# A change to a kernel

A Trainium2 kernel in Tile. Each change is traced through the code before it is run; then its result is given, and at the end why.

## The inputs

From the reference program:

~~~python
D_MODEL = 2048
BATCH = 1
SEQ = 256
DEPTH = 2
HEAD_DIM = 128
N_HEADS = D_MODEL // HEAD_DIM
N_HEADS_FOX = N_HEADS // 2
N_HEADS_DIL = N_HEADS - N_HEADS_FOX
DILATED_PATTERNS = ((128, 1), (512, 4), (2048, 16))
N_HEADS_NSA = N_HEADS
N_KV_NSA = 4
CMP_BLOCK = 32
CMP_STRIDE = 16
SLC_BLOCK = 64
N_SELECT = 16
WINDOW_NSA = 512
Q_BLOCK = 128
NSA_Q_BLOCK = 32
ROPE_THETA = 500000.0
ROPE_DIM = HEAD_DIM // 4
D_FF = 4 * D_MODEL
EPS = 1e-6
NEG = -1e30
FORCED_SCORE = 1e9
SCALE = HEAD_DIM ** -0.5
N_EVEN = (DEPTH + 1) // 2
N_ODD = DEPTH // 2
FOX_W = N_HEADS_FOX * HEAD_DIM
DIL_W = N_HEADS_DIL * HEAD_DIM
EVEN_IN = 4 * FOX_W + N_HEADS_FOX + 3 * DIL_W
Q_NSA_W = N_HEADS_NSA * HEAD_DIM
KV_NSA_W = N_KV_NSA * HEAD_DIM
ODD_IN = Q_NSA_W + 6 * KV_NSA_W + 3 * N_HEADS_NSA
kernel_name = 'hybrid_fox_dilated_nsa_trunk'
_drawn_inputs = setup_inputs
def setup_inputs(seed: int = 0) -> dict:
    key = jax.random.key(seed)
    keys = iter(jax.random.split(key, 40))
    def nrm(shape, scale):
        return jax.random.normal(next(keys), shape, jnp.float32) * scale
    def gain(shape):
        return 1.0 + 0.02 * jax.random.normal(next(keys), shape, jnp.float32)
    D = D_MODEL
    return {
        'x': nrm((BATCH, SEQ, D), 1.0),
        'ln_mix_g': gain((DEPTH, D)),
        'ln_mlp_g': gain((DEPTH, D)),
        'w_mlp_up': nrm((DEPTH, D, D_FF), D ** -0.5),
        'w_mlp_down': nrm((DEPTH, D_FF, D), D_FF ** -0.5),
        'even_w_in': nrm((N_EVEN, D, EVEN_IN), D ** -0.5),
        'even_b_f': nrm((N_EVEN, N_HEADS_FOX), 0.1),
        'even_w_out': nrm((N_EVEN, FOX_W + DIL_W, D), (FOX_W + DIL_W) ** -0.5),
        'even_g_q_fox': gain((N_EVEN, HEAD_DIM)),
        'even_g_k_fox': gain((N_EVEN, HEAD_DIM)),
        'even_g_q_dil': gain((N_EVEN, HEAD_DIM)),
        'even_g_k_dil': gain((N_EVEN, HEAD_DIM)),
        'odd_w_in': nrm((N_ODD, D, ODD_IN), D ** -0.5),
        'odd_w_out': nrm((N_ODD, Q_NSA_W, D), Q_NSA_W ** -0.5),
        'odd_phi_k_pe': nrm((N_ODD, CMP_BLOCK, HEAD_DIM), 0.1),
        'odd_phi_k_w1': nrm((N_ODD, CMP_BLOCK * HEAD_DIM, HEAD_DIM), (CMP_BLOCK * HEAD_DIM) ** -0.5),
        'odd_phi_k_w2': nrm((N_ODD, HEAD_DIM, HEAD_DIM), HEAD_DIM ** -0.5),
        'odd_phi_v_pe': nrm((N_ODD, CMP_BLOCK, HEAD_DIM), 0.1),
        'odd_phi_v_w1': nrm((N_ODD, CMP_BLOCK * HEAD_DIM, HEAD_DIM), (CMP_BLOCK * HEAD_DIM) ** -0.5),
        'odd_phi_v_w2': nrm((N_ODD, HEAD_DIM, HEAD_DIM), HEAD_DIM ** -0.5),
        'odd_g_q': gain((N_ODD, HEAD_DIM)),
        'odd_g_kc': gain((N_ODD, HEAD_DIM)),
        'odd_g_ks': gain((N_ODD, HEAD_DIM)),
        'odd_g_kw': gain((N_ODD, HEAD_DIM)),
    }
def setup_inputs(seed=0):
    import zlib
    import numpy as np
    out = dict(_drawn_inputs(seed))
    spreads = {}
    factors = {'ln_mix_g': 5.054,
     'even_b_f': 4.992,
     'even_g_q_fox': 8.0,
     'even_g_k_fox': 8.0,
     'even_g_q_dil': 8.0,
     'even_g_k_dil': 8.0,
     'odd_phi_k_pe': 8.0,
     'odd_phi_v_pe': 7.899,
     'odd_g_q': 8.0,
     'odd_g_kc': 8.0,
     'odd_g_ks': 8.0,
     'odd_g_kw': 8.0}
    for name, (base, spread) in spreads.items():
        noise = np.random.default_rng([zlib.crc32(name.encode()), seed]).standard_normal(out[name].shape)
        drawn = base * np.exp(spread * noise) if base else spread * noise
        out[name] = jnp.asarray(drawn.astype(out[name].dtype))
    for name, factor in factors.items():
        out[name] = (out[name] * factor).astype(out[name].dtype)
    return out
~~~

## The kernel

This version passes the check below. Parts that the changes do not touch are left out, as marked.

~~~python
import math
from contextlib import ExitStack
import numpy as np
import concourse.bass as bass
import concourse.tile as tile
from concourse import mybir
from concourse._compat import with_exitstack
F32 = mybir.dt.float32
F32R = mybir.dt.float32r
AF = mybir.ActivationFunctionType
ALU = mybir.AluOpType
AX = mybir.AxisListType
S = 256
D = 2048
DFF = 8192
HD = 128
KT = D // 128
NT = KT // 2
ROOM = 2
NB = D // 512
EPS = 1e-6
NEG = -1e30
SCALE = HD ** -0.5
NCMP = 15
ROPE = 32
FOX_W = 1024
class Layout:
    def __init__(self, items):
        self.at, n = {}, 0
        for name, w in items:
            self.at[name] = (n, w)
            n += w
        self.width = n
    def __call__(self, t, name):
        a, w = self.at[name]
        return t[:, a:a + w]
ROPED = ("qd", "kd", "oq", "oks", "okw", "okc")
VEC = Layout(
# ... lines 39 to 41 left out
ROWS = Layout([("row_" + n, ROPE) for n in ROPED] + [("swp_" + n, ROPE) for n in ROPED])
CON = Layout([("mask", 384), ("lc", 384), ("mc", 2 * NCMP), ("m01", 2 * NCMP)])
ROT = Layout([("cos", 2 * ROPE), ("sin", 2 * ROPE), ("cosc", ROPE), ("sinc", ROPE), ("triu", 256)])
def constants():
    c = {CON: np.zeros((128, CON.width), np.float32), ROT: np.zeros((128, ROT.width), np.float32)}
    def put(name, a):
        for lay in c:
            if name in lay.at:
                at, w = lay.at[name]
                c[lay][:a.shape[0], at:at + w] = a
    inv = (1.0 / (np.float32(500000.0) ** (np.arange(0, ROPE, 2, dtype=np.float32) / np.float32(ROPE)))).astype(np.float32)
    def tables(pos):
        ang = pos.astype(np.float32)[:, None] * inv
        cs, sn = np.cos(ang).astype(np.float32), np.sin(ang).astype(np.float32)
        return np.concatenate([cs, cs], 1), np.concatenate([-sn, sn], 1)
# ... lines 57 to 59 left out
    a, b = tables(np.tile(np.arange(NCMP) * 16 + 31, 4))
# ... lines 61 to 66 left out
    def lc(dist):
        n = ((dist >= 0) & (dist <= 128)).astype(int)
        n += (dist >= 0) & (dist % 4 == 0) & (dist // 4 <= 128)
        n += (dist >= 0) & (dist % 16 == 0) & (dist // 16 <= 128)
        return np.where(n > 0, np.log(np.maximum(n, 1)), NEG).astype(np.float32)
# ... lines 72 to 78 left out
class Task:
    def __init__(self, gen):
        self.gen, self.ready, self.when, self.kind, self.done = gen, 0, None, None, False
class Background:
    APART = {"s": 4, "t": 3, "o": 5, "d": 3}
    def __init__(self):
        self.tasks, self.t, self.last = [], 0, {}
    def spawn(self, gen, delay=2):
        task = Task(gen)
        task.ready = self.t + delay
        self.tasks.append(task)
        return task
    def step(self, task):
        try:
            wait = next(task.gen)
            wait, task.kind = wait if isinstance(wait, tuple) else (wait, None)
            task.ready, task.when = (self.t, wait) if callable(wait) else (self.t + wait, None)
        except StopIteration:
            task.done = True
            self.tasks.remove(task)
    def slot(self, room=1):
        self.t += 1
        for task in sorted(self.tasks, key=lambda x: x.ready):
            k = task.kind
            if (room and task.ready <= self.t and (task.when is None or task.when())
                    and (k is None or self.last.get(k, -99) + self.APART[k] <= self.t)):
                if k:
                    self.last[k] = self.t
                self.step(task)
                room -= 1
    def need(self, *tasks):
        while any(not x.done for x in tasks):
            self.slot()
@with_exitstack
def trunk_kernel(ctx: ExitStack, tc: tile.TileContext, x, w_up, w_down, even_w_in, even_w_out,
                 odd_w_in, odd_w_out, k_w1, k_w2, v_w1, v_w2, vec, rows, con, rot_in, ident_in, out):
    nc = tc.nc
    pool = ctx.enter_context(tc.tile_pool(name="sb", bufs=1))
    psum = ctx.enter_context(tc.tile_pool(name="ps", bufs=1, space=bass.MemoryType.PSUM))
    ctx.enter_context(tc.manual_schedule())
    def sb(name, shape, dt=F32):
        return pool.tile(shape, dt, name=name)
    bank = [psum.tile([128, 512], F32, name=f"bank{i}") for i in range(8)]
# ... lines 122 to 127 left out
    NRAW, NHL = 3, 4
# ... lines 129 to 131 left out
    T = [sb(f"t{i}", [128, 1024]) for i in range(10)]
    SQ = [sb(f"sq{i}", [128, 512]) for i in range(2)]
    NHT = 8
    WARM = 2
    SM = [sb(f"sm{i}", [128, 384]) for i in range(NHT)]
# ... lines 137 to 145 left out
    def load_x(a, b):
        nc.sync.dma_start(xs[:, :, a * 128:b * 128], xv[:, :, a * 128:b * 128])
    def load_tables():
        nc.scalar.dma_start(T[8][:, :ROWS.width], rows)
        nc.scalar.dma_start(T[9][:, :ROT.width], rot_in)
        nc.scalar.dma_start(cons, con)
# ... lines 152 to 159 left out
    def chunk(pieces):
        chunks.append(pieces)
        return len(chunks) - 1
    def weight_chunk(w, k0, nk, segs):
        width = sum(n for _, n in segs)
        pieces, at = [], 0
        for c0, n in segs:
            src = w[k0 * 128:(k0 + nk) * 128, c0:c0 + n].rearrange("(k p) c -> p k c", p=128)
            pieces.append((nk, width, at, n, src))
            at += n
        return chunk(pieces)
    X_WITH = {(0, 0): (0, 2), (0, 1): (2, 4), (1, 0): (4, 8), (2, 0): (8, 12), (2, 1): (12, 16)}
    def load(c):
        r = raw[c % NRAW]
        for k0 in range(2 if c <= 2 else 1):
            if (c, k0) in X_WITH:
                load_x(*X_WITH[c, k0])
            for nk, width, at, n, src in chunks[c]:
                dst = r[:, :nk * width].rearrange("p (k c) -> p k c", k=nk)[:, :, at:at + n]
                ks = slice(k0, k0 + 1) if c <= 2 else slice(0, nk)
                nc.sync.dma_start(dst[:, ks], src[:, ks])
    def split(u):
        c, off, cols, gen, _ = units[u]
        r = raw[c % NRAW][:, off:off + cols]
        h, lo = wh[u % NHL][:, :cols], wl[u % NHL][:, :cols]
        for i in (range(0, cols, 512) if u == 0 else (None,)):
            at = slice(i, i + 512) if u == 0 else slice(0, cols)
            nc.scalar.activation(h[:, at], r[:, at], AF.Copy)
            if u:
                yield
            nc.vector.tensor_tensor(lo[:, at], r[:, at], h[:, at], ALU.subtract)
        left[c] -= 1
    left = []
    def run():
# ... lines 194 to 197 left out
        def loads():
            nonlocal loaded
            while loaded < len(chunks) and (loaded < NRAW or left[loaded - NRAW] == 0):
                load(loaded)
                loaded += 1
        def ahead(u):
            return split(u) if u < len(units) and units[u][4] else iter(())
        loads()
        first = norms[0].tasks[0]
        for u in range(NHL - 1):
            if not first.done:
                bg.step(first)
            for _ in ahead(u):
                pass
            loads()
        load_tables()
        for u, (c, _, _, gen, is_split) in enumerate(units):
            rest = ahead(u + NHL - 1)
            next(rest, None)
            for _ in gen(u):
                bg.slot(2 if u < NT else ROOM)
                next(rest, None)
            for _ in rest:
                pass
            if not is_split:
                left[c] -= 1
            loads()
    def a_units(w, segs, lhs, kts, evac, banks, pre=None, nk=4):
# ... lines 226 to 228 left out
        for i0 in range(0, len(kts), nk):
            group = kts[i0:i0 + nk]
            assert group == list(range(group[0], group[0] + nk))
            ci = weight_chunk(w, group[0], nk, segs)
            step = per if ci else 1
            for j0 in range(0, nk, step):
                ks = group[j0:j0 + step]
                def gen(u, ks=ks, per=step, first=(i0 + j0 == 0), last=(i0 + j0 + step >= len(kts))):
# ... lines 237 to 243 left out
                    if first or last:
                        for hf in range(2):
                            o = bks[hf]
                            for n, k in enumerate(ks):
                                st = first and n == 0
                                nc.tensor.matmul(o, lhs(k, 0, hf), h[:, n], start=st, stop=False)
                                nc.tensor.matmul(o, lhs(k, 0, hf), lo[:, n], start=False, stop=False)
                                nc.tensor.matmul(o, lhs(k, 1, hf), h[:, n], start=False,
                                                 stop=last and n == len(ks) - 1)
                                if n < len(ks) - 1:
                                    yield
                            if last:
                                evac(hf, o)
                            yield
                    else:
                        for n, k in enumerate(ks):
                            for i, (part, w_) in enumerate(((0, h), (0, lo), (1, h))):
                                for hf in range(2):
                                    nc.tensor.matmul(bks[hf], lhs(k, part, hf), w_[:, n], start=False, stop=False)
                                    if 2 * i + hf in (2, 5):
                                        yield
                units.append((ci, j0 * width, step * width, gen, True))
    def wide_units(w, segs, lhs, evac, banks, pre):
        for i0 in range(0, KT, 2):
            ci = weight_chunk(w, i0, 2, segs)
            for k in (i0, i0 + 1):
                def gen(u, k=k):
                    pre([k])
                    h, lo = wh[u % NHL], wl[u % NHL]
                    for cb in range(2):
                        at = slice(cb * 512, cb * 512 + 512)
                        for hf in range(2):
                            o = banks[2 * cb + hf]
                            nc.tensor.matmul(o, lhs(k, 0, hf), h[:, at], start=k == 0, stop=False)
                            nc.tensor.matmul(o, lhs(k, 0, hf), lo[:, at], start=False, stop=False)
                            nc.tensor.matmul(o, lhs(k, 1, hf), h[:, at], start=False, stop=k == KT - 1)
                            if k == KT - 1:
                                evac(cb, hf, o)
                            yield
                units.append((ci, (k - i0) * 1024, 1024, gen, True))
    def t_units(w, c0, m, rhs, evac, pre):
        ci = weight_chunk(w, 0, KT, [(c0, m)])
        def gen(u):
# ... lines 287 to 290 left out
            for k in range(KT):
                nc.tensor.matmul(o, h[:, k], rhs(k), start=k == 0, stop=False)
                nc.tensor.matmul(o[:, :S], lo[:, k], rhs(k)[:, :S], start=False, stop=k == KT - 1)
                if k % 4 == 3 and k < KT - 1:
                    yield
            a, b = T[8][:m, 0:S], T[8][:m, S:2 * S]
            nc.scalar.activation(a, o[:, S:], AF.Copy)
            nc.vector.tensor_tensor(b, o[:, :S], a, ALU.add)
            def turn():
                t = rotate("tp", bank[3:5])
                for hf in range(2):
                    nc.tensor.transpose(t[:, hf * m:(hf + 1) * m], b[:, hf * 128:(hf + 1) * 128], ident[:m, :m])
                for hf in range(2):
                    evac(hf, t[:, hf * m:(hf + 1) * m])
                yield 2
# ... lines 306 to 308 left out
    turned = []
    def blocks(dst, src):
        nc.vector.transpose(dst.rearrange("p (q j i) -> p q j i", q=4, j=4), src.rearrange("p (j q i) -> p q j i", j=4, q=4))
    def across(dst, src, a):
        for q in range(4):
            nc.sync.dma_start(dst[32 * q:32 * q + 32].rearrange("i (s a c) -> i s a c", a=4, c=128)[:, :, a],
                              src[32 * a:32 * a + 32].rearrange("i (s q c) -> i s q c", q=4, c=128)[:, :, q])
    class Norm:
        def __init__(self, name, gain):
            self.gain = gain
            self.ss = sb("ss_" + name, [128, 2, NB])
            self.r = sb("r_" + name, [128, 6])
            self.r2 = sb("r2_" + name, [128, 2])
            self.tasks = {}
            self.rtask = None
        def square(self, n, hf):
            nc.scalar.activation(SQ[hf], xs[:, hf, n * 512:(n + 1) * 512], AF.Square,
                                 accum_out=self.ss[:, hf, n:n + 1])
        def stats(self):
            r = self.r
            nc.vector.tensor_reduce(r[:, 2:4], self.ss, AX.X, ALU.add)
            nc.vector.tensor_scalar(r[:, 2:4], r[:, 2:4], 1.0 / D, EPS, op0=ALU.mult, op1=ALU.add)
            nc.gpsimd.tensor_tensor(r[:, 0:2], r[:, 2:4], nhalf[:, 0:2], ALU.pow)
            nc.vector.tensor_scalar(r[:, 2:4], r[:, 0:2], HD ** -0.5, None, op0=ALU.mult)
            nc.vector.tensor_scalar(r[:, 4:6], r[:, 0:2], -1.0, None, op0=ALU.mult)
            nc.vector.tensor_tensor(self.r2, r[:, 0:2], r[:, 0:2], ALU.mult)
        def transpose(self, n, banks):
            for m in range(2):
                b = banks[m]
                for i in range(2):
                    for hf in range(2):
                        k = 4 * n + 2 * m + i
                        nc.tensor.transpose(b[:, i * S + hf * 128:i * S + hf * 128 + 128],
                                            xs[:, hf, k * 128:(k + 1) * 128], ident)
                for i in range(2):
                    k = 4 * n + 2 * m + i
                    g = self.gain[:, k:k + 1]
                    nc.scalar.activation(xT[:, k, 0], b[:, i * S:(i + 1) * S], AF.Copy, scale=g)
                    nc.vector.scalar_tensor_tensor(xT[:, k, 1], b[:, i * S:(i + 1) * S], g, xT[:, k, 0],
                                                   op0=ALU.mult, op1=ALU.subtract)
                yield 2
        def rows(self):
            if not self.rtask.done:
                bg.need(self.rtask)
            return self.r
        def start(self, n, banks, delay):
            self.tasks[n] = bg.spawn(self.transpose(n, banks), delay)
# ... lines 356 to 365 left out
                if j < 4:
                    x_, g, h, lo = self.tile_parts(d, n, j)
                    nc.scalar.activation(h, x_, AF.Copy, scale=g)
                if j:
                    x_, g, h, lo = self.tile_parts(d, n, j - 1)
                    nc.vector.scalar_tensor_tensor(lo, x_, g, h, op0=ALU.mult, op1=ALU.subtract)
                yield 1
        def tile_parts(self, d, n, j):
            k = 4 * n + j
            return (d.rearrange("p (s j t) -> p j s t", s=8, j=4)[:, j], self.gain[:, k:k + 1],
                    *(xT[:, k, part].rearrange("p (s t) -> p s t", s=8) for part in range(2)))
        def put(self, n, turned_, banks):
            if n < turned_:
                self.tasks[n] = bg.spawn(self.turn(n), 2)
            else:
                self.start(n, banks, 4)
        def need(self, ks):
            for n in {k // 4 for k in ks}:
                bg.need(self.tasks[n])
    norms = [Norm("a0", v_("gmix0")), Norm("m0", v_("gmlp0")), Norm("a1", v_("gmix1")), Norm("m1", v_("gmlp1"))]
    def xl(k, part, hf):
        return xT[:, k, part, hf * 128:(hf + 1) * 128]
    def xr(k):
        return xT[:, k].rearrange("p a t -> p (a t)")
    rot = {"main": 0, "tp": 0, "s": 0, "sq": 0}
    def rotate(name, of):
        rot[name] += 1
        return of[(rot[name] - 1) % len(of)]
    owner = {}
    class Prep:
        def __init__(self, norm, src, dst, col, rope, free=None, late=0):
            self.late = late
            self.norm, self.src, self.dst, self.col, self.rope = norm, src, dst, col, rope
            self.ms = rotate_stat()
            self.free, self.task = free, None
        def evac(self, hf, ps):
            r = self.norm.rows()
            if hf == 0 and self.src.name in owner:
                bg.need(owner[self.src.name])
            q = self.src[:, hf * 512:(hf + 1) * 512]
            sq = SQ[hf]
            nc.scalar.activation(q, ps, AF.Copy, scale=r[:, hf:hf + 1])
            nc.scalar.activation(sq, ps, AF.Square, scale=r[:, 2 + hf:3 + hf])
            nc.vector.tensor_reduce(self.ms[:, hf * 4:hf * 4 + 4], sq.rearrange("p (h d) -> p h d", h=4), AX.X, ALU.add)
            if hf == 1:
                self.task = owner[self.src.name] = bg.spawn(self.rest(), 2 + self.late)
        def rest(self):
            ms = self.ms
            nc.vector.tensor_scalar(ms, ms, EPS, None, op0=ALU.add)
            nc.gpsimd.tensor_tensor(ms, ms, nhalf, ALU.pow)
            yield 4, "d"
            for hf in range(2):
                q = self.src[:, hf * 512:(hf + 1) * 512].rearrange("p (h d) -> p h d", h=4)
                f = ms[:, hf * 4:hf * 4 + 4, None].to_broadcast([128, 4, HD])
                nc.vector.tensor_tensor(q, q, f, ALU.mult)
                if self.rope is not None:
                    rope(q, self.rope[0][:, hf], self.rope[1][:, hf], 128)
                if hf == 0:
                    yield 3, "d"
            yield 4
            yield (self.free or (lambda: True))
            yield from self.turn()
        def turn(self):
            for hf in range(2):
                blocks(self.dst[:, hf * 512:(hf + 1) * 512], self.src[:, hf * 512:(hf + 1) * 512])
            yield 2
            for a in range(4):
                across(self.src, self.dst, a)
                yield 3
            yield 8
            nc.scalar.activation(self.dst.rearrange("p (j s t) -> p j s t", j=4, s=8),
                                 self.src.rearrange("p (s j t) -> p j s t", s=8, j=4), AF.Copy,
                                 **({} if self.col is None else {"scale": self.col}))
            yield 2
    class Gate(Prep):
        def __init__(self, norm, src, dst):
            super().__init__(norm, src, dst, None, None)
        def evac(self, hf, ps):
            r = self.norm.rows()
            if hf == 0 and self.src.name in owner:
                bg.need(owner[self.src.name])
            nc.scalar.activation(self.src[:, hf * 512:(hf + 1) * 512], ps, AF.Exp, scale=r[:, 4 + hf:5 + hf])
            if hf == 1:
                self.task = owner[self.src.name] = bg.spawn(self.rest(), 2)
        def rest(self):
            for hf in range(2):
                q = self.src[:, hf * 512:(hf + 1) * 512]
                nc.vector.tensor_scalar(q, q, 1.0, 3.0e38, op0=ALU.add, op1=ALU.min)
                for i in range(0, 512, 128):
                    nc.vector.reciprocal(q[:, i:i + 128], q[:, i:i + 128])
                    yield 2, "d"
            yield 4
            yield from self.turn()
    msn = [0]
    MS = [sb(f"ms{i}", [128, 8]) for i in range(4)]
    def rotate_stat():
        msn[0] += 1
        return MS[(msn[0] - 1) % 4]
    def rope(q, ct, st, rows):
        nh = q.shape[1]
        a, b = ab[0][:rows, :nh], ab[1][:rows, :nh]
        cb = ct[:rows, None, :].to_broadcast([rows, nh, ROPE])
        nc.vector.tensor_tensor(a, q[:, :, :ROPE], cb, ALU.mult)
        for i in range(2):
            sb_ = st[:rows, None, i * 16:i * 16 + 16].to_broadcast([rows, nh, 16])
            nc.vector.tensor_tensor(b[:, :, i * 16:i * 16 + 16], q[:, :, 16 - i * 16:32 - i * 16], sb_, ALU.mult)
        nc.vector.tensor_tensor(q[:, :, :ROPE], a, b, ALU.add)
    rt, cols = {}, {}
    def tables():
        cs_, rw = T[9], T[8]
        for n in ROPED[:5]:
            rt[n] = (sb("rc_" + n, [128, 2, ROPE]), sb("rs_" + n, [128, 2, ROPE]))
            for t, base, g in zip(rt[n], ("cos", "sin"), ("row_", "swp_")):
                nc.vector.tensor_tensor(t, ROT(cs_, base).rearrange("p (h d) -> p h d", h=2),
                                        ROWS(rw, g + n)[:, None, :].to_broadcast([128, 2, ROPE]), ALU.mult)
        rt["okc"] = (sb("rc_okc", [128, 1, ROPE]), sb("rs_okc", [128, 1, ROPE]))
        nc.vector.tensor_tensor(rt["okc"][0][:, 0], ROT(cs_, "cosc"), ROWS(rw, "row_okc"), ALU.mult)
        nc.vector.tensor_tensor(rt["okc"][1][:, 0], ROT(cs_, "sinc"), ROWS(rw, "swp_okc"), ALU.mult)
        cc = sb("colsc", [128, 4])
        nc.vector.scalar_tensor_tensor(cc[:, 0:1], v_("gqf"), SCALE, v_("gkf"), op0=ALU.mult, op1=ALU.mult)
        nc.vector.tensor_scalar(cc[:, 1:2], v_("col_qd"), SCALE, None, op0=ALU.mult)
        nc.vector.tensor_scalar(cc[:, 2:3], v_("col_oq"), SCALE, None, op0=ALU.mult)
        nc.vector.tensor_copy(triu, ROT(cs_, "triu"))
        cols.update(fox=cc[:, 0:1], qd=cc[:, 1:2], oq=cc[:, 2:3],
                    kd=v_("col_kd"), oks=v_("col_oks"), okw=v_("col_okw"), okc=v_("col_okc"))
    free_ht = list(range(NHT))
    def scores(s, qT, kT, bias=None):
        nc.tensor.matmul(s[:, 0:128], qT[:, 0:128], kT[:, 0:128], start=True, stop=bias is None)
        if bias is not None:
            for p in range(2):
                nc.tensor.matmul(s[:, 0:128], bias(0, p), triu[:, 0:128], start=False, stop=p == 1)
        nc.tensor.matmul(s[:, 128:384], qT[:, 128:256], kT, start=True, stop=bias is None, skip_group_check=True)
        if bias is not None:
            for p in range(2):
                nc.tensor.matmul(s[:, 128:384], bias(0, p), triu, start=False, stop=False, skip_group_check=True)
            for p in range(2):
                nc.tensor.matmul(s[:, 256:384], bias(1, p), triu[:, 0:128], start=False, stop=p == 1, skip_group_check=True)
    def softmax(s, mask, sm, st, gate=None):
        for hf, (a, b) in enumerate(((0, 128), (128, 384))):
            nc.vector.tensor_tensor_reduce(sm[:, a:b], s[:, a:b], mask[:, a:b], -1.0, 3.0e38, ALU.add, ALU.min,
                                           st[:, hf:hf + 1])
            nc.scalar.activation(sm[:, a:b], sm[:, a:b], AF.Exp, bias=st[:, hf:hf + 1], scale=-1.0,
                                 accum_out=st[:, 2 + hf:3 + hf])
        yield 2
        nc.vector.reciprocal(st[:, 4:6], st[:, 2:4])
        if gate is not None:
            nc.vector.tensor_tensor(st[:, 4:6], st[:, 4:6], gate, ALU.mult)
        for hf, (a, b) in enumerate(((0, 128), (128, 384))):
            nc.vector.tensor_scalar(sm[:, a:b], sm[:, a:b], st[:, 4 + hf:5 + hf], None, op0=ALU.mult)
    def transposed(sm, pt):
        b = rotate("tp", bank[3:5])
        for i in range(3):
            nc.tensor.transpose(b[:, i * 128:(i + 1) * 128], sm[:, i * 128:(i + 1) * 128], ident)
        nc.scalar.activation(pt, b[:, :384], AF.Copy)
    def values(o, v, h, pt, first, last):
        nc.tensor.matmul(o, v[:, h * 128:(h + 1) * 128], pt[:, 0:256], start=first, stop=False)
        nc.tensor.matmul(o[:, 128:256], v[:, 512 + h * 128:512 + (h + 1) * 128], pt[:, 256:384], start=False, stop=last)
    def parts(head, ps, gate=None):
        if gate is not None:
            t = SQ[head % 2][:, 0:S]
            nc.vector.tensor_tensor(t, ps, gate, ALU.mult)
            ps = t
        nc.scalar.activation(big[:, head, 0], ps, AF.Copy)
        yield 1
        nc.vector.tensor_tensor(big[:, head, 1], ps, big[:, head, 0], ALU.subtract)
    heads = {}
    n0 = norms[0]
    def start0():
        for n in range(NB):
            n0.start(n, (bank[4 + 2 * (n % 2)], bank[5 + 2 * (n % 2)]), max(0, 14 * n - 10))
        def rest():
            for n in range(NB):
                for hf in range(2):
                    n0.square(n, hf)
                yield 8
            n0.stats()
            yield 2
            tables()
        n0.rtask = bg.spawn(rest(), 16)
    start0()
    main3 = lambda: (rotate("main", bank[0:3]), rotate("main", bank[0:3]))
    nlf = [sb(f"nlf{p}", [128, 2, 8], F32R) for p in range(2)]
    def evac_fa(hf, ps):
        z = stat[hf]
        nc.vector.scalar_tensor_tensor(z[:, 0:8], ps, n0.r[:, hf:hf + 1], v_("bf"), op0=ALU.mult, op1=ALU.add)
        nc.vector.tensor_scalar(z[:, 8:16], z[:, 0:8], -1.0, None, op0=ALU.mult)
        nc.vector.tensor_tensor(z[:, 8:16], z[:, 8:16], z[:, 0:8], ALU.min)
        nc.vector.tensor_scalar(z[:, 0:8], z[:, 0:8], 0.0, None, op0=ALU.min)
        nc.scalar.activation(z[:, 8:16], z[:, 8:16], AF.Exp)
        nc.scalar.activation(z[:, 8:16], z[:, 8:16], AF.Ln, bias=1.0)
        nc.vector.tensor_tensor(z[:, 0:8], z[:, 8:16], z[:, 0:8], ALU.subtract)
        nc.vector.tensor_copy(nlf[0][:, hf], z[:, 0:8])
        nc.vector.tensor_tensor(nlf[1][:, hf], z[:, 0:8], nlf[0][:, hf], ALU.subtract)
    def in_proj(segs, evac, norm, nk=4):
        return a_units(W, segs, xl, list(range(KT)), evac, main3, norm.need, nk=nk)
    def plain(norm, dst, then=None):
        def evac(hf, ps):
            nc.scalar.activation(dst[:, hf * 512:(hf + 1) * 512], ps, AF.Copy, scale=norm.rows()[:, hf:hf + 1])
            if hf == 1 and then:
                then()
        return evac
    def even_head(kind, i, head, qT, kT, v, preps, gate):
        yield (lambda: all(p.task and p.task.done for p in preps) and turned[0].done and free_ht), "s"
        t = free_ht.pop(0)
        s = rotate("s", bank[5:7])
        if kind == "fox":
            scores(s, qT, kT, lambda tt, p: nlf[p][:, tt, head:head + 1].to_broadcast([128, 128]))
        else:
            scores(s, qT, kT)
        yield from softmax(s, c_("mask") if kind == "fox" else c_("lc"), SM[t], stat[t])
        yield 6, "t"
        transposed(SM[t], SM[t])
        yield 7
        yield (lambda: gate is None or gate and gate[0].task and gate[0].task.done), "o"
        o = bank[7][:, (head % 2) * 256:(head % 2) * 256 + 256]
        values(o, v, i, SM[t], True, True)
        yield from parts(head, o, gate and gate[0].dst[:, i * S:(i + 1) * S])
        free_ht.append(t)
    W = even_w_in
    qs = [T[0], T[1]]
    nblk = 0
    for kind, base, h0 in (("fox", 0, 0), ("dil", 4 * FOX_W + 8, 8)):
        for blk in range(2):
            qT, kT, v = (T[2], T[3], T[6]) if nblk % 2 == 0 else (T[4], T[5], T[7])
            nblk += 1
            preps, evacs = [], []
            for j, (dst, nm) in enumerate(((qT, "q"), (kT, "k"))):
                def evac(hf, ps, j=j, dst=dst, nm=nm, preps=preps, kind=kind, blk=blk):
                    if hf == 0:
                        n0.rows()
                        if kind == "dil":
                            bg.need(*[heads[blk * 4 + i] for i in range(4)])
                        if kind == "fox":
                            p = Prep(n0, qs[j], dst, cols["fox"] if nm == "q" else None, None, late=14 if j and blk == 0 else 0)
                        else:
                            p = Prep(n0, qs[j], dst, cols[nm + "d"], rt[nm + "d"])
                        preps.append(p)
                    preps[j].evac(hf, ps)
                evacs.append(evac)
                if nblk > 1:
                    in_proj([(base + j * FOX_W + blk * 512, 512)], evac, n0)
            if nblk == 1:
                wide_units(W, [(0, 512), (FOX_W, 512)], xl, lambda cb, hf, ps, evacs=evacs: evacs[cb](hf, ps), bank[0:4], n0.need)
            if nblk == 1:
                t_units(W, 4 * FOX_W, 8, xr, evac_fa, n0.need)
            gate = [] if kind == "fox" else None
            def then(kind=kind, blk=blk, h0=h0, qT=qT, kT=kT, v=v, preps=preps, gate=gate):
                for i in range(4):
                    head = h0 + blk * 4 + i
                    heads[head] = bg.spawn(even_head(kind, i, head, qT[:, i * S:(i + 1) * S], kT[:, i * S:(i + 1) * S], v, preps, gate), 1 + i)
            in_proj([(base + 2 * FOX_W + blk * 512, 512)], plain(n0, v, then), n0)
            if kind == "fox":
                def gate_evac(hf, ps, blk=blk, gate=gate):
                    if hf == 0:
                        gate.append(Gate(n0, qs[1], T[8 + blk]))
                    gate[0].evac(hf, ps)
                in_proj([(3 * FOX_W + blk * 512, 512)], gate_evac, n0)
    def out_proj(w, ready, norm, passes, turned_):
        def bl(k, part, hf):
            return big[:, k, part, hf * 128:(hf + 1) * 128]
        for first, last in passes:
            for n in range(NB):
                def evac(hf, ps, n=n, last=last):
                    xd = xs[:, hf, n * 512:(n + 1) * 512]
                    nc.vector.tensor_tensor(xd, ps, xd, ALU.add)
                    if last < KT:
                        return
                    norm.square(n, hf)
                    if hf == 1:
                        norm.put(n, turned_, (bank[4 + 2 * (n % 2)], bank[5 + 2 * (n % 2)]))
                        if n == NB - 1:
                            norm.rtask = bg.spawn(stats(norm), 4)
                a_units(w, [(n * 512, 512)], bl, list(range(first, last)), evac, main3, ready)
    def stats(norm):
        norm.stats()
        yield 2
    def mlp(layer, norm, nxt):
        up, down = w_up[layer], w_down[layer]
        NBLK = DFF // 1024
        def hid(b):
            return big[:, (b % 2) * 8:(b % 2) * 8 + 8]
        def up_units(b):
            for g in range(2):
                def evac(hf, ps, g=g):
# ... lines 650 to 653 left out
                    def rest():
                        for a in range(4):
                            across(d, turned_, a)
                            yield 2
                        yield 20
                        nc.vector.scalar_tensor_tensor(d, d, 0.0, d, op0=ALU.max, op1=ALU.mult)
                        yield 2
                        q = d.rearrange("p (s j t) -> p j s t", s=8, j=4)
                        h, lo = (hid(b)[:, 4 * g:4 * g + 4, part].rearrange("p j (s t) -> p j s t", s=8) for part in range(2))
                        nc.scalar.activation(h, q, AF.Copy)
                        nc.vector.tensor_tensor(lo, q, h, ALU.subtract)
                        yield 1
                    if hf == 1:
                        heads["hid", b, g] = bg.spawn(rest(), 1)
                a_units(up, [(b * 1024 + g * 512, 512)], xl, list(range(KT)), evac,
                        lambda g=g: (bank[4 + 2 * g], bank[5 + 2 * g]), norm.need)
        def down_units(b):
            for n in range(NB):
                bks = (bank[2 * n], bank[2 * n + 1])
                def evac(hf, ps, n=n):
                    if n == 0 and hf == 0 and b == 0:
                        bg.need(norm.rtask)
                    xd = xs[:, hf, n * 512:(n + 1) * 512]
                    nc.vector.scalar_tensor_tensor(xd, ps, norm.r2[:, hf:hf + 1], xd, op0=ALU.mult, op1=ALU.add)
                    if b < NBLK - 1:
                        return
                    if nxt is not None:
                        nxt.square(n, hf)
                        if hf == 1:
                            m = 2 * ((n + 3) % 4)
                            nxt.put(n, 3, (bank[m], bank[m + 1]))
                            if n == NB - 1:
                                nxt.rtask = bg.spawn(stats(nxt), 4)
                    else:
                        nc.sync.dma_start(out[hf * 128:(hf + 1) * 128, n * 512:(n + 1) * 512], xd)
                a_units(down, [(n * 512, 512)],
                        lambda k, part, hf: hid(b)[:, k - 8 * b, part, hf * 128:(hf + 1) * 128],
                        list(range(8 * b, 8 * b + 8)), evac, lambda bks=bks: bks,
                        lambda ks: bg.need(*[heads["hid", b, g] for g in range(2)]))
        for b in range(NBLK):
# ... lines 694 to 697 left out
    def even_ready(ks):
        for k in ks:
            bg.need(heads[k])
# ... lines 701 to 703 left out
    W = odd_w_in
    Q_W, KV_W = 2048, 512
# ... lines 706 to 711 left out
    XA, XB = T[6], T[7]
# ... lines 713 to 720 left out
    def evac_gt(hf, ps):
        g = gates[:, hf]
        nc.scalar.activation(g, ps, AF.Exp, scale=n1.r[:, 4 + hf:5 + hf])
        nc.vector.tensor_scalar(g, g, 1.0, 3.0e38, op0=ALU.add, op1=ALU.min)
        nc.vector.reciprocal(g, g)
    comp, tok = {}, {}
    def compress_in(kind, src):
        pe = v_("pe" + kind)
        for m in range(2):
            b = rotate("tp", bank[3:5])
            for i in range(2):
                for hf in range(2):
                    g = 2 * m + i
                    nc.tensor.transpose(b[:, i * S + hf * 128:i * S + hf * 128 + 128],
                                        src[:, hf * 512 + g * 128:hf * 512 + (g + 1) * 128], ident)
            bv = b.rearrange("p (n l) -> p n l", l=16)
            for dst, at in ((XA, 0), (XB, 16)):
                nc.vector.tensor_tensor(dst[:, m * 512:(m + 1) * 512].rearrange("p (n l) -> p n l", l=16), bv,
                                        pe[:, None, at:at + 16].to_broadcast([128, 32, 16]), ALU.add)
            yield 2
    def phi_units(kind, w1):
        state = {}
        for half in range(2):
            ci = chunk([(16, 128, 0, 128, w1[half * 2048:(half + 1) * 2048].rearrange("(k p) c -> p k c", p=128))])
            def gen(u, half=half, ci=ci):
# ... lines 746 to 749 left out
                X = (XA, XB)[half].rearrange("p (g n l) -> p g n l", g=4, l=16)
                r = raw[ci % NRAW].rearrange("p (k c) -> p k c", c=128)
                for i in range(16):
                    nc.tensor.matmul(o, r[:, i], X[:, :, half:half + NCMP, i], start=half == 0 and i == 0,
                                     stop=half == 1 and i == 15)
                    if i % 8 == 7 and i < 15:
                        yield
                if half == 1:
                    comp[kind] = bg.spawn(compress_out(kind, o), 0)
                yield
            units.append((ci, 0, 2048, gen, False))
    def compress_out(kind, ps):
        tmp = T[8] if kind == "k" else T[7][:, 512:1024]
        u, p, th = tmp[:, 0:60], tmp[:, 64:124], tmp[:, 128:188]
        nc.scalar.activation(u, ps, AF.Copy)
        nc.vector.tensor_tensor(p, u, u, ALU.mult)
        nc.vector.tensor_scalar(p, p, 0.044715, 1.0, op0=ALU.mult, op1=ALU.add)
        nc.vector.tensor_tensor(p, p, u, ALU.mult)
        nc.scalar.activation(th, p, AF.Tanh, scale=math.sqrt(2.0 / math.pi))
        nc.vector.scalar_tensor_tensor(th, th, 1.0, u, op0=ALU.add, op1=ALU.mult)
        g = gel[kind]
        nc.vector.tensor_scalar(g.rearrange("p g n -> p (g n)"), th, 0.5, None, op0=ALU.mult)
# ... lines 772 to 789 left out
        nc.tensor.matmul(b[:60, :128], g.rearrange("p g n -> p (g n)"), w2["k"], start=True, stop=True)
        kn = tmp[:60, 256:384]
        sc = tmp[:60, 384:512]
        st = cst[0][:60]
        nc.scalar.activation(kn, b[:60, :128], AF.Copy)
        nc.scalar.activation(sc, b[:60, :128], AF.Square, scale=HD ** -0.5, accum_out=st[:, 0:1])
        nc.vector.tensor_scalar(st[:, 0:1], st[:, 0:1], EPS, None, op0=ALU.add)
        nc.gpsimd.tensor_tensor(st[:, 1:2], st[:, 0:1], nhalf[:60, 0:1], ALU.pow)
        nc.vector.tensor_scalar(kn, kn, st[:, 1:2], None, op0=ALU.mult)
        rope(kn[:, None, :], rt["okc"][0][:, 0], rt["okc"][1][:, 0], 60)
        yield 12, "t"
        b = rotate("tp", bank[3:5])
        nc.tensor.transpose(b[:, 0:60], kn, ident[:60, :60])
        nc.scalar.activation(kcT.rearrange("p g n -> p (g n)"), b[:, 0:60], AF.Copy, scale=cols["okc"])
    def odd_comp(g, qT, prep):
        yield (lambda: prep[0].task and prep[0].task.done and comp["k"].done and comp["v"].done and turned[1].done), "s"
        b = rotate("s", bank[5:7])[:, 0:128].rearrange("p (f h n) -> p f h n", f=2, h=4)
        c, st = cs, cst[g % 2]
        for hf in range(2):
            for h in range(4):
                nc.tensor.matmul(b[:, hf, h, 0:NCMP], qT[:, h * S + hf * 128:h * S + (hf + 1) * 128], kcT[:, g],
                                 start=True, stop=True, skip_group_check=True)
        cv = c[:, :, :, 0:NCMP]
        def bc(name):
            return c_(name).rearrange("p (f n) -> p f n", f=2)[:, :, None, :].to_broadcast([128, 2, 4, NCMP])
        def per(at):
            return st[:, at:at + 8].rearrange("p (f h) -> p f h", f=2)
        nc.vector.tensor_tensor(cv, b[:, :, :, 0:NCMP], bc("mc"), ALU.add)
        nc.vector.tensor_reduce(per(0), cv, AX.X, ALU.max)
        nc.vector.tensor_tensor(cv, cv, per(0)[:, :, :, None].to_broadcast([128, 2, 4, NCMP]), ALU.subtract)
        nc.scalar.activation(cv, cv, AF.Exp)
        nc.vector.tensor_tensor(cv, cv, bc("m01"), ALU.mult)
        nc.vector.tensor_reduce(per(0), cv, AX.X, ALU.add)
        nc.vector.tensor_scalar(st[:, 0:8], st[:, 0:8], 1e-30, None, op0=ALU.max)
        nc.vector.reciprocal(st[:, 0:8], st[:, 0:8])
        gt = gates.rearrange("p f (h b) -> p f h b", b=3)[:, :, 4 * g:4 * g + 4, 0]
        nc.vector.tensor_tensor(per(0), per(0), gt, ALU.mult)
        nc.vector.tensor_tensor(cv, cv, per(0)[:, :, :, None].to_broadcast([128, 2, 4, NCMP]), ALU.mult)
        yield 10, "t"
        t = rotate("tp", bank[3:5])
        for hf in range(2):
            nc.tensor.transpose(t[:, hf * 128:(hf + 1) * 128], c[:, hf].rearrange("p h n -> p (h n)"), ident)
        nc.scalar.activation(pcT[g % 2], t[:, :S], AF.Copy)
        yield 4
    def odd_head(g, i, qT, prep, ctask):
        head = 4 * g + i
        yield (lambda: prep[0].task and prep[0].task.done and kprep["s"].task.done and kprep["w"].task.done
               and len(free_ht) > 1), "s"
        ts_ = [free_ht.pop(0), free_ht.pop(0)]
        gt = gates.rearrange("p f (h b) -> p f h b", b=3)
        for br, kT in enumerate((ksT, kwT)):
            if br:
                yield 2, "s"
            s = rotate("s", bank[5:7])
            scores(s, qT[:, i * S:(i + 1) * S], kT[:, g * S:(g + 1) * S])
            yield from softmax(s, c_("mask"), SM[ts_[br]], stat[ts_[br]], gt[:, :, head, 1 + br])
        for br in range(2):
            yield 4, "t"
            transposed(SM[ts_[br]], SM[ts_[br]])
        yield 5
        yield (lambda: ctask.done and vdone), "o"
        o = bank[7][:, (head % 2) * 256:(head % 2) * 256 + 256]
        nc.tensor.matmul(o, vcz[g // 2][:, g % 2, i], pcT[g % 2], start=True, stop=False)
        values(o, vs, g, SM[ts_[0]], False, False)
        values(o, vw, g, SM[ts_[1]], False, True)
        yield from parts(head, o)
        free_ht.extend(ts_)
    kprep = {}
    def comp_block(kind, c0):
        src = qs[0 if kind == "k" else 1]
        def then():
            tok[kind] = bg.spawn(compress_in(kind, src), 2)
        in_proj([(c0, 512)], plain(n1, src, then), n1)
    comp_block("k", Q_W)
    t_units(W, Q_W + 6 * KV_W, 48, xr, evac_gt, n1.need)
    phi_units("k", k_w1)
    comp_block("v", Q_W + KV_W)
    def k_block(which, c0, dst, nm):
        def evac(hf, ps):
            if hf == 0:
                kprep[which] = Prep(n1, qs[which == "w"], dst, cols[nm], rt[nm])
            kprep[which].evac(hf, ps)
        in_proj([(c0, 512)], evac, n1)
# ... lines 873 to 875 left out
    def q_block(g):
        prep = []
        def evac(hf, ps):
            qT = qTs[g % 2]
            if hf == 0:
                prep.append(Prep(n1, qs[g % 2], qT, cols["oq"], rt["oq"],
                                 (lambda: all(heads[("o", 4 * (g - 2) + i)].done for i in range(4))) if g >= 2 else
                                 (lambda: comp["v"].done)))
            prep[0].evac(hf, ps)
            if hf == 1:
                ct = bg.spawn(odd_comp(g, qT, prep), 2)
                for i in range(4):
                    heads[("o", 4 * g + i)] = bg.spawn(odd_head(g, i, qT, prep, ct), 2 + i)
# ... lines 889 to 896 left out
    def odd_ready(ks):
        for k in ks:
            bg.need(heads[("o", k)])
# ... lines 900 to 902 left out
def packed_vectors(i):
    v = {VEC: np.zeros((128, VEC.width), np.float32), ROWS: np.zeros((128, ROWS.width), np.float32)}
    def put(name, a):
        lay = VEC if name in VEC.at else ROWS
        at, w = lay.at[name]
        v[lay][:, at:at + w] = a
# ... lines 909 to 922 left out
def kernel(**inputs):
# ... lines 924 to 937 left out
    }
    nc = _bacc.Bacc("TRN2", target_bir_lowering=False, num_devices=1)
    args = [nc.dram_tensor(f"in_{n}", a.shape, _mybir.dt.from_np(a.dtype), kind="ExternalInput").ap()
            for n, a in arrays.items()]
    args.append(nc.dram_tensor("out_x", (S, D), F32, kind="ExternalOutput").ap())
# ... lines 943 to 947 left out
~~~

## The check

Each version is built for the chip and then run in the instruction-level simulator with its race detector on. The run must end, and the outputs must be finite and agree with the reference within bounds. A version can fail by a data race, a semaphore race, a deadlock, NaN or inf, wrong values, a read of memory that it has not written, or a refusal by the build. The simulator fills memory that was never written with NaN and refuses most reads of bytes that still belong to an earlier tile. Tile gives a tile its slot at its first write; tiles of one tag take their slots in the order in which the code first writes them, while other ready work may be reordered; a deadlock over slots is found when the kernel is built. The race detector takes semaphore waits and drains, with what follows from them, as order. Queue order serves between TensorE's matmuls and transposes, except in the row-tile case below; on another engine it does not order a compute instruction's write after an earlier compute instruction's read, whatever the distance. It also counts as data races, when nothing orders them, two engines on one PSUM bank and 32-partition quadrant, reads included; two matmuls from different row tiles of one tiling mode into one bank and quadrant; and two Pool instructions in which different Q7 cores both read or both write the same 16 partitions, the cores being counted from each operand's start partition. A wait on an engine's compute instruction covers its earlier compute instructions. Most reads of SBUF or PSUM bytes last written under another tensor's name are refused, padding included.

## Change 1, to the kernel above

~~~diff
--- before.py
+++ after.py
@@ -406,11 +406,12 @@
             sq = SQ[hf]
             nc.scalar.activation(q, ps, AF.Copy, scale=r[:, hf:hf + 1])
             nc.scalar.activation(sq, ps, AF.Square, scale=r[:, 2 + hf:3 + hf])
-            nc.vector.tensor_reduce(self.ms[:, hf * 4:hf * 4 + 4], sq.rearrange("p (h d) -> p h d", h=4), AX.X, ALU.add)
             if hf == 1:
                 self.task = owner[self.src.name] = bg.spawn(self.rest(), 2 + self.late)
         def rest(self):
             ms = self.ms
+            for hf in range(2):
+                nc.vector.tensor_reduce(ms[:, hf * 4:hf * 4 + 4], SQ[hf].rearrange("p (h d) -> p h d", h=4), AX.X, ALU.add)
             nc.vector.tensor_scalar(ms, ms, EPS, None, op0=ALU.add)
             nc.gpsimd.tensor_tensor(ms, ms, nhalf, ALU.pow)
             yield 4, "d"
@@ -501,16 +502,19 @@
             for p in range(2):
                 nc.tensor.matmul(s[:, 256:384], bias(1, p), triu[:, 0:128], start=False, stop=p == 1, skip_group_check=True)
     def softmax(s, mask, sm, st, gate=None):
-        for hf, (a, b) in enumerate(((0, 128), (128, 384))):
+        halves = list(enumerate(((0, 128), (128, 384))))
+        for hf, (a, b) in halves:
             nc.vector.tensor_tensor_reduce(sm[:, a:b], s[:, a:b], mask[:, a:b], -1.0, 3.0e38, ALU.add, ALU.min,
                                            st[:, hf:hf + 1])
+        yield 1
+        for hf, (a, b) in halves:
             nc.scalar.activation(sm[:, a:b], sm[:, a:b], AF.Exp, bias=st[:, hf:hf + 1], scale=-1.0,
                                  accum_out=st[:, 2 + hf:3 + hf])
         yield 2
         nc.vector.reciprocal(st[:, 4:6], st[:, 2:4])
         if gate is not None:
             nc.vector.tensor_tensor(st[:, 4:6], st[:, 4:6], gate, ALU.mult)
-        for hf, (a, b) in enumerate(((0, 128), (128, 384))):
+        for hf, (a, b) in halves:
             nc.vector.tensor_scalar(sm[:, a:b], sm[:, a:b], st[:, 4 + hf:5 + hf], None, op0=ALU.mult)
     def transposed(sm, pt):
         b = rotate("tp", bank[3:5])
@@ -817,7 +821,9 @@
         nc.vector.tensor_tensor(cv, b[:, :, :, 0:NCMP], bc("mc"), ALU.add)
         nc.vector.tensor_reduce(per(0), cv, AX.X, ALU.max)
         nc.vector.tensor_tensor(cv, cv, per(0)[:, :, :, None].to_broadcast([128, 2, 4, NCMP]), ALU.subtract)
+        yield 1
         nc.scalar.activation(cv, cv, AF.Exp)
+        yield 1
         nc.vector.tensor_tensor(cv, cv, bc("m01"), ALU.mult)
         nc.vector.tensor_reduce(per(0), cv, AX.X, ALU.add)
         nc.vector.tensor_scalar(st[:, 0:8], st[:, 0:8], 1e-30, None, op0=ALU.max)
@@ -825,7 +831,7 @@
         gt = gates.rearrange("p f (h b) -> p f h b", b=3)[:, :, 4 * g:4 * g + 4, 0]
         nc.vector.tensor_tensor(per(0), per(0), gt, ALU.mult)
         nc.vector.tensor_tensor(cv, cv, per(0)[:, :, :, None].to_broadcast([128, 2, 4, NCMP]), ALU.mult)
-        yield 10, "t"
+        yield 7, "t"
         t = rotate("tp", bank[3:5])
         for hf in range(2):
             nc.tensor.transpose(t[:, hf * 128:(hf + 1) * 128], c[:, hf].rearrange("p h n -> p (h n)"), ident)
~~~

### Trace

1. The diff, hunk by hunk.
 - Hunk 1: `Prep.evac` loses the `tensor_reduce` of `sq` into `self.ms[:, hf * 4:hf * 4 + 4]`. `Prep.rest` gains a loop of two reduces reading `SQ[0]` and `SQ[1]` into `ms`, [128, 4] each.
 - Hunk 2: `softmax` puts `yield 1` between the two `tensor_tensor_reduce` calls and the two Exp activations; `halves` becomes a list. Touches `sm`, `st`, and the score bank `s`.
 - Hunk 3: `odd_comp` gains a `yield 1` before Exp and another after it. Touches `cs` through `cv`, and `cst[g % 2]`.
 - Hunk 4: in `odd_comp`, `yield 10, "t"` becomes `yield 7, "t"`.

2. Hunk 1, legality. The operands are the same: an SBUF fp32 [128, 4, 128] view reduced along the free axis into [128, 4]. `ms` is a `MS` tile of 8 columns; the two reduces cover columns 0:4 and 4:8 before `tensor_scalar(ms, ms, EPS, ...)` reads all 8. The engine and memory are unchanged, so nothing is refused here.

3. Hunk 1, who else writes `SQ`. The printed writers are `Norm.square` (`SQ[hf]`), `Prep.evac` (`sq = SQ[hf]`), and `parts` with a gate (`SQ[head % 2][:, 0:S]`). There are only two tiles, `SQ = [sb(f"sq{i}", [128, 512]) for i in range(2)]`, common to all Prep objects. Before the change the read followed the write within one call of `evac`, with no yield between. Now it sits in a task spawned with `2 + self.late`. Question: can another writer be issued in that gap?

4. The first block by hand. With `nblk == 1` the `wide_units` call covers q (`cb` 0) and k (`cb` 1) together, with banks `bank[0:4]`. At `k == KT - 1`, which is 15, the loop calls `evac(cb, hf, o)` in the order (0,0), (0,1), (1,0), (1,1), with one `yield` after each.
 - (0,0): `n0.rows()` makes certain that `rtask` is done. The q Prep is created with `late=0`, as j is 0. `SQ[0]` receives q's squares for tokens 0 to 127.
 - The yield gives one `bg.slot`.
 - (0,1): `SQ[1]` receives q's squares for tokens 128 to 255. Since `hf == 1`, `rest` is spawned at time t0, so `task.ready` is t0 + 2.
 - The yield makes `slot` raise `self.t` to t0 + 1. The test `task.ready <= self.t` is false, so `rest` does not start.
 - (1,0): the k Prep is made. `sq = SQ[0]`, and the Square activation overwrites `SQ[0]` with k's squares.
 - The yield raises the time to t0 + 2; this is the earliest that q's `rest` can start through `slot`. It reduces `SQ[0]`, now k's, and `SQ[1]`, still q's if room allowed the start here.
 
5. Could something force `rest` before (1,0)? In the k evac, `n0.rows()` calls `bg.need` only if `rtask` is unfinished, and it finished at (0,0). The `kind == "dil"` wait does not apply. `if hf == 0 and self.src.name in owner` looks up `qs[1]`, whereas q's task is registered under `qs[0]`; no earlier Prep or Gate has used `qs[1]`, since this is the first block. The last unit's `pre([k])` precedes all four evacs. The runner's `bg.slot(2 if u < NT else ROOM)` is called once per yield and its room does not override the readiness test. Nothing brings the read forward, so the overwrite is met on every run of the generator.

6. Is this a race instead? The instructions are issued in the order Square(q), Square(k), reduce for q. Tile tracks the accesses of `SQ[0]` and places semaphores for them in that order, so the reduce waits on the k Square. The order is complete; it is just the wrong order for the data. No undefined bytes are read, since `SQ[0]` is fully written each time.

7. Size of the error. For tokens 0 to 127 in heads 0 to 3 of the fox part, q is multiplied by the inverse rms of k instead of its own. Mean squares over 128 elements from different random weights differ by roughly a tenth per head and row. `even_g_q_fox` and `even_g_k_fox` carry factors of 8, so a fully normalised score is about 64 · sqrt(128) ≈ 724 times a cosine whose spread is near 0.09, giving logits with a spread near 64. A several-per-cent scale change moves such logits by several units, and the softmax weights change visibly. The values stay positive under the `pow`, so they stay finite.

8. k's task in the same block has `late=14`, ready 16 slots after its spawn. The next units are `t_units` with `evac_fa`, which does not touch `SQ`, then the v projection and the gate, whose evacs do not use `SQ` either. This closes for k in the first block. In the second fox block the gated `parts` of heads 0 to 3 write `SQ[head % 2]` from background tasks; these may also fall into a pending Prep window, which depends on slot timing. It is a second possible fault of the same kind.

9. Hunk 2. Across `yield 1` the data carried are `sm` and `st[:, 0:2]`. Both belong to a slot `t` taken by `free_ht.pop(0)` and returned only after `parts`; other heads hold different indices. The bank `s` is read only by the reduces before the yield, so its later rotation is harmless. The other printed writer of `stat`, `evac_fa`, belongs to the first block's `t_units`, before any head can pass its `turned[0].done` condition. Harmless.

10. Hunks 3 and 4. `cs` is one buffer for all groups, so the span it is held matters. Before: 10 slots at least to the transposes. After: 1 + 1 + 7 = 9 at least. The vector and scalar chain still precedes the transposes in issue order, and Tile orders them on `cs`. The next group's `odd_comp` waits for its own q Prep, which follows a whole projection of KT = 16 row tiles. The unit counts of that projection lie partly in left-out lines of `a_units`, but the hold is not longer by count alone. `cst[g % 2]` alternates between groups. No fault is shown here.

11. Weighing. The certain fault is the `SQ[0]` overwrite at (1,0), one slot before q's reduce can start. It is an ordered read of the wrong data, so no race, hang, unwritten byte or refusal comes ahead of it. The gated `parts` collision is only possible. The forecast is finite but wrong outputs, through wrong normalisation of the first four q heads on half the tokens and sharply peaked softmaxes.

Verdict before the run: it gives wrong values (chance of passing: 4 in 100).

### Result

The version produced NaN or inf.

~~~text
NonfiniteError: ms0_139 has 16640 nan elements, 25.390625%
~~~

## Trying a fix

Step 8's window: `ms0` is the second fox block's k; broadcast, it has 65536 elements, and 16640 is 130 head-row pairs times 128, near half of the 256 sums that `parts` left signed. The reduce must precede `evac`'s yield; `parts` holds `SQ` across its own yield and is mended too.

~~~diff
--- before.py
+++ after.py
@@ -407,10 +407,9 @@
             nc.scalar.activation(q, ps, AF.Copy, scale=r[:, hf:hf + 1])
             nc.scalar.activation(sq, ps, AF.Square, scale=r[:, 2 + hf:3 + hf])
+            nc.vector.tensor_reduce(self.ms[:, hf * 4:hf * 4 + 4], sq.rearrange("p (h d) -> p h d", h=4), AX.X, ALU.add)
             if hf == 1:
                 self.task = owner[self.src.name] = bg.spawn(self.rest(), 2 + self.late)
         def rest(self):
             ms = self.ms
-            for hf in range(2):
-                nc.vector.tensor_reduce(ms[:, hf * 4:hf * 4 + 4], SQ[hf].rearrange("p (h d) -> p h d", h=4), AX.X, ALU.add)
             nc.vector.tensor_scalar(ms, ms, EPS, None, op0=ALU.add)
             nc.gpsimd.tensor_tensor(ms, ms, nhalf, ALU.pow)
@@ -531,5 +530,6 @@
             ps = t
         nc.scalar.activation(big[:, head, 0], ps, AF.Copy)
-        yield 1
+        if gate is None:
+            yield 1
         nc.vector.tensor_tensor(big[:, head, 1], ps, big[:, head, 0], ALU.subtract)
     heads = {}
~~~

Each square is reduced before any other task can be issued, which also closes the overwrite of step 4. A gated `parts` now writes and last reads `SQ` in one step, so no `evac` falls between. The yields of `softmax` and `odd_comp` stay. No tile is added. The remaining risk is the shifted slot timing, chiefly the single `cs` shared by the groups; its minimum hold of 9 slots against 10 makes a new overlap unlikely. Chance of passing: 88 in 100.

The patched version passed the check.

The patched version passed, consistent with the cause; it was not run on a chip. It cures the fault and gives up hunk 1's later reduce, while hunks 2 to 4 stay. "`evac`'s yield" is the unit generator's, after `evac` returns. "Must precede" is stricter than needed: in the first block each half of q's squares has only to be reduced before k's Square of that half, and later, separate scratch for `parts` would keep it out of the gap. The slot at which `parts` enters the gap depends partly on left-out lines; the NaN in `ms0` and its count are the evidence that it did. No run tested the `parts` hunk alone.

## Why change 1 failed

The rule is in the code. A `Prep` may reduce `SQ[hf]` only while that tile still holds its own squares, because two tiles serve every `Prep`, `Norm.square` and gated `parts`. Before the change the reduce directly followed the Square, with no yield between, and that protected it. A chip would be harmed too, since the issued program itself normalises by the wrong data.

The trace in hindsight. Step 8 reached the place and left it: "a second possible fault of the same kind". It did not ask what `parts` leaves there. The printed `nc.vector.tensor_tensor(t, ps, gate, ALU.mult)` writes attention output times gate, which has either sign, so the sum under `pow` can be negative. Step 7's "The values stay positive under the `pow`" holds for the first block's overwrite by k's squares, and step 11 carried it into the verdict. Ranking by certainty also misled: the first-block fault is finite and would show at the output comparison, while the NaN stopped the run at `ms0`.

The overwrite of steps 4 to 6 stands from the code: q's `rest` cannot start before k's Square on `SQ[0]`. That it alone exceeds the bounds was not run. Steps 9 and 10 found no fault, and the patched version keeps those hunks and passed.

To carry over. When a read of shared scratch is moved from beside its write into a later task, list every writer that can run in the gap. Any of them that overwrites the data makes the read wrong; the sign and range of what it leaves, against the operation that follows, here a negative power, tell whether the result is merely wrong or NaN.
